# A change to a kernel

A Trainium2 kernel in Tile. Each change is traced through the code before it is run; then its result is given, and at the end why.

## The inputs

From the reference program:

~~~python
D_MODEL = 1024
BATCH = 1
SEQ = 256
DEPTH = 2
CHUNK = 64
Q_BLOCK = 128
N_BRANCH = 4
BRANCH_WIDTH = 512
SC_WIDTH = 512
SC_CONV_LEN = 3
CF_WIDTH = 512
CF_CONV_LEN = 31
MLA_HEADS = 8
MLA_NOPE = 64
MLA_ROPE = 32
MLA_V = 64
MLA_Q_RANK = 256
MLA_KV_RANK = 128
ROPE_THETA = 10000.0
SB_HEADS = 8
SB_HEAD_DIM = 64
D_FF = 3584
N_EXPERTS = 8
TOP_K = 2
N_DENSE = (DEPTH + 1) // 2
N_MOE = DEPTH // 2
DN_ALPHA = (2 * DEPTH) ** 0.25
DN_BETA = (8 * DEPTH) ** -0.25
LN_EPS = 1e-5
RMS_EPS = 1e-6
IN_SIZES = (
    3 * SC_WIDTH,
    2 * CF_WIDTH,
    MLA_Q_RANK,
    MLA_KV_RANK,
    MLA_ROPE,
    3 * SB_HEADS * SB_HEAD_DIM,
    N_BRANCH * D_MODEL,
)
IN_COLS = sum(IN_SIZES)
kernel_name = "hybrid_gated_conv_mla_stickbreak_moe"
_drawn_inputs = setup_inputs
def setup_inputs(seed: int = 0) -> dict:
    key = jax.random.key(seed)
    ks = jax.random.split(key, 32)
    L = DEPTH
    D = D_MODEL
    def nrm(i, shape, scale):
        return jax.random.normal(ks[i], shape, jnp.float32) * scale
    x = nrm(0, (BATCH, SEQ, D), 1.0)
    offsets = jax.random.randint(ks[1], (BATCH, 1), 0, 4 * SEQ)
    positions = (offsets + jnp.arange(SEQ)[None, :]).astype(jnp.int32)
    return {
        'x': x,
        'positions': positions,
        'w_in': nrm(2, (L, D, IN_COLS), D ** -0.5),
        'b_gate': nrm(3, (L, N_BRANCH * D), 0.02),
        'sc_conv': nrm(4, (L, SC_CONV_LEN, SC_WIDTH), SC_CONV_LEN ** -0.5),
        'cf_conv': nrm(5, (L, CF_CONV_LEN, CF_WIDTH), CF_CONV_LEN ** -0.5),
        'cf_conv_bias': nrm(6, (L, CF_WIDTH), 0.02),
        'cf_ln_g': 1.0 + nrm(7, (L, CF_WIDTH), 0.02),
        'cf_ln_b': nrm(8, (L, CF_WIDTH), 0.02),
        'mla_q_norm': 1.0 + nrm(9, (L, MLA_Q_RANK), 0.02),
        'mla_w_uq': nrm(10, (L, MLA_Q_RANK, MLA_HEADS * (MLA_NOPE + MLA_ROPE)), MLA_Q_RANK ** -0.5),
        'mla_kv_norm': 1.0 + nrm(11, (L, MLA_KV_RANK), 0.02),
        'mla_w_ukv': nrm(12, (L, MLA_KV_RANK, MLA_HEADS * (MLA_NOPE + MLA_V)), MLA_KV_RANK ** -0.5),
        'w_branch': nrm(13, (L, N_BRANCH, BRANCH_WIDTH, D), BRANCH_WIDTH ** -0.5 * DN_BETA),
        'w_out': nrm(14, (L, D, D), D ** -0.5 * DN_BETA),
        'ln_mix_g': 1.0 + nrm(15, (L, D), 0.02),
        'ln_mix_b': nrm(16, (L, D), 0.02),
        'ln_ffn_g': 1.0 + nrm(17, (L, D), 0.02),
        'ln_ffn_b': nrm(18, (L, D), 0.02),
        'ffn_w_gate': nrm(19, (N_DENSE, D, D_FF), D ** -0.5),
        'ffn_w_up': nrm(20, (N_DENSE, D, D_FF), D ** -0.5),
        'ffn_w_down': nrm(21, (N_DENSE, D_FF, D), D_FF ** -0.5 * DN_BETA),
        'router_w': nrm(22, (N_MOE, D, N_EXPERTS), D ** -0.5),
        'exp_w_gate': nrm(23, (N_MOE, N_EXPERTS, D, D_FF), D ** -0.5),
        'exp_w_up': nrm(24, (N_MOE, N_EXPERTS, D, D_FF), D ** -0.5),
        'exp_w_down': nrm(25, (N_MOE, N_EXPERTS, D_FF, D), D_FF ** -0.5 * DN_BETA),
    }
def setup_inputs(seed=0):
    import zlib
    import numpy as np
    out = dict(_drawn_inputs(seed))
    spreads = {}
    factors = {'b_gate': 8.0,
     'cf_conv_bias': 8.0,
     'cf_ln_g': 8.0,
     'cf_ln_b': 8.0,
     'mla_q_norm': 8.0,
     'mla_kv_norm': 8.0}
    for name, (base, spread) in spreads.items():
        noise = np.random.default_rng([zlib.crc32(name.encode()), seed]).standard_normal(out[name].shape)
        drawn = base * np.exp(spread * noise) if base else spread * noise
        out[name] = jnp.asarray(drawn.astype(out[name].dtype))
    for name, factor in factors.items():
        out[name] = (out[name] * factor).astype(out[name].dtype)
    return out
~~~

## The kernel

This version passes the check below. Parts that the changes do not touch are left out, as marked.

~~~python
import math
from collections import deque
import numpy as np
import concourse.bass as bass
import concourse.tile as tile
from concourse import mybir
F32 = mybir.dt.float32
F32R = mybir.dt.float32r
BF16 = mybir.dt.bfloat16
I32 = mybir.dt.int32
AF = mybir.ActivationFunctionType
OP = mybir.AluOpType
AX = mybir.AxisListType
ET = mybir.EngineType
PSUM = bass.MemoryType.PSUM
D = 1024
S = 256
KD = D // 128
DEPTH = 2
# ... lines 20 to 22 left out
DFF = 3584
FT = DFF // 128
FC = DFF // 512
NE = 8
ALPHA = float((2 * DEPTH) ** 0.25)
LN_EPS, RMS_EPS = 1e-5, 1e-6
CB = 16
# ... lines 30 to 34 left out
V_QN, V_KN, V_LMG, V_LMB, V_LFG, V_LFB, NV = 180, 182, 183, 191, 199, 207, 215
K_FREQ, K_SIGN, K_LNE, K_RMSE, K_HPI, K_LNE4, K_LNEA, NK = 0, 1, 2, 3, 4, 5, 6, 8
def _mixer_plan(l):
    w = ("w_in", l)
    p = []
    def unit(name, cols, src=w, k=KD):
# ... lines 41 to 53 left out
    for i in range(2):
        hs = range(4 * i, 4 * i + 4)
# ... lines 56 to 65 left out
    for pos, n in enumerate(BR_ORDER):
# ... lines 67 to 71 left out
        if pos == 0:
# ... lines 73 to 76 left out
            p.append(("sbv", "M", w, KD, np.arange(SB0 + 1024, SB0 + 1536)))
# ... lines 78 to 80 left out
def _plan():
    p = _mixer_plan(0)
    fg, fu = ("ffn_w_gate", 0), ("ffn_w_up", 0)
    p.append(("head", "K", [fg, fu] * 2, KD, [np.arange(j * 128, j * 128 + 128) for j in (0, 0, 1, 1)]))
    for j in range(2, FT):
        c = np.arange(j * 128, j * 128 + 128)
        p.append(("fg", "S", fg, KD, c))
        p.append(("fu", "S", fu, KD, c))
    for d in range(8):
# ... lines 90 to 99 stand in the diff
    return p
def _blocks(item):
    _, mode, _, k, cols = item
    return 32 if mode == "R" else k * len(cols) if mode == "K" else k * len(cols) // 128
# ... lines 104 to 109 stand in the diff
    pos = 0
    def put(blocks):
        nonlocal pos
        n = blocks.shape[0]
        i = 0
        while i < n:
            c, o = divmod(pos, CB)
            m = min(CB - o, n - i)
            w[c, :, o:o + m, :] = blocks[i:i + m].transpose(1, 0, 2)
            pos += m
            i += m
    def source(src):
        m = a[src[0]]
        for j in src[1:]:
            m = m[j]
        return m
    def take(src, cols):
        m = source(src)
        if np.array_equal(cols, np.arange(cols[0], cols[0] + len(cols))):
            return m[:, cols[0]:cols[0] + len(cols)]
        return np.concatenate([m[:, j:j + 1] for j in cols], axis=1)
    for _, mode, src, k, cols in PLAN:
        if mode == "R":
            r = source(src)[cols * 512:(cols + 1) * 512]
# ... lines 134 to 141 left out
def _pack_vectors(a):
    out = np.empty((DEPTH, 128, NV), np.float32)
# ... lines 144 to 159 left out
def _constants():
    k = np.zeros((128, NK), np.float32)
    f = 1.0 / (np.float32(10000.0) ** (np.arange(16, dtype=np.float32) * np.float32(2.0 / ROPE)))
    k[:, K_FREQ] = np.tile(f.astype(np.float32), 8)
    k[:, K_SIGN] = np.tile(np.repeat(np.float32([-1.0, 1.0]), 16), 4)
    k[:, K_LNE] = LN_EPS
    k[:, K_LNE4] = 4 * LN_EPS
    k[:, K_LNEA] = LN_EPS / ALPHA ** 2
# ... lines 168 to 174 stand in the diff
        self.nc, self.w = nc, w
        self.raw, self.hi, self.lo = raw, hi, lo
# ... lines 177 to 183 stand in the diff
        self.loaded, self.split, self.pos, self.item = m
    def load(self, n=CB):
        if self.loaded < NBLK:
            c, o = divmod(self.loaded, CB)
            s = slice(o * 128, (o + n) * 128)
            self.nc.sync.dma_start(self.raw[(c + 1) % RAW_BUFS][:, s], self.w[c][:, s])
# ... lines 190 to 196 stand in the diff
            self.nc.scalar.activation(h, r, AF.Copy)
            self.nc.vector.tensor_tensor(lo, r, h.bitcast(F32), OP.subtract)
# ... lines 199 to 204 stand in the diff
    def take(self, n=1):
        c, o = divmod(self.pos, CB)
        assert o + n <= CB
        ahead = self.pos // self.grain * self.grain + self.look * CB + self.grain
        self.prepare(max(self.pos + n, min(ahead, self.limit, max(2 * CB, 2 * self.pos + RAMP))))
        self.pos += n
        s = slice(o * 128, (o + n) * 128)
        return self.hi[c % HL_BUFS][:, s], self.lo[c % HL_BUFS][:, s]
def trunk(tc, xt_d, pos_d, w_d, vec_d, rw_d, rows_d, cst_d, out):
    nc = tc.nc
    V, A, P, G = nc.vector, nc.scalar, nc.tensor, nc.gpsimd
    with tc.tile_pool(name="const", bufs=1) as cp, \
            tc.tile_pool(name="xp", bufs=1) as xp, \
# ... lines 218 to 225 stand in the diff
            nc.sync.dma_start(x0[:, 2 * i:2 * i + 2], xt_d[:, 2 * i:2 * i + 2])
            st.load(4)
        st.load(8)
        st.load(8)
        kc = cp.tile([128, NK], F32, name="kc")
        nc.sync.dma_start(kc, cst_d)
        vec = cp.tile([128, DEPTH, NV], F32, name="vec")
        nc.sync.dma_start(vec, vec_d.rearrange("l p v -> p l v"))
# ... lines 234 to 237 left out
        rw = cp.tile([128, KD, NE], F32, name="rw")
        nc.sync.dma_start(rw, rw_d)
        while st.loaded < (RAW_BUFS - 1) * CB:
            st.load()
        def split_to(h, lo, src):
            A.activation(h, src, AF.Copy)
            V.tensor_tensor(lo, src, h.bitcast(F32), OP.subtract)
        xs = [xp.tile([128, KD, S], F32R, name=n) for n in ("xh", "xl")]
        for i in range(4):
            split_to(*(t[:, 2 * i:2 * i + 2] for t in xs), x0[:, 2 * i:2 * i + 2])
            st.prepare(4 * i + 4, 4)
        st.load()
        xh, xl = ([t[:, j] for j in range(KD)] for t in xs)
# ... lines 251 to 253 left out
        G.iota(jp, pattern=[[1, 128]], base=0, channel_multiplier=-1)
        ident = cp.tile([128, 128], F32, name="ident")
        V.tensor_scalar(ident, jp, 0.0, None, op0=OP.is_equal)
        low = cp.tile([128, 128], F32, name="low")
        V.tensor_scalar(low, jp, 0.0, None, op0=OP.is_lt)
        upp = cp.tile([128, 128], F32, name="upp")
        V.tensor_scalar(upp, jp, 0.0, None, op0=OP.is_gt)
# ... lines 261 to 267 left out
        small = {n: cp.tile([128] + d, t, name=n) for n, d, t in (
# ... lines 269 to 273 left out
        iota = cp.tile([128, 128], F32, name="iota")
        G.iota(jp, pattern=[[1, 128]], base=0, channel_multiplier=0)
# ... lines 276 to 311 left out
                    (xp.tile([128, KD, S], F32R, name="xh"), xp.tile([128, KD, S], F32R, name="xl"))]
# ... lines 313 to 333 left out
        def unit(name, rh, rl, k, pool, late=None):
            tick(k)
            st.begin(name)
            ps = pool.tile([128, S], F32, name="A")
            for i in range(k):
                if late and i == k - 3:
                    late()
                wh, wl = st.take()
# ... lines 342 to 345 left out
        def first_units(n, rh, rl, pool):
            st.begin("head")
            ps = [pool.tile([128, S], F32, name="A") for _ in range(n)]
            for i in range(KD):
                for p in ps:
                    wh, wl = st.take()
# ... lines 352 to 362 left out
        def residual_units(name, rh, rl, k, X, pa, pt, bp, tp, l, g0, b0, al, eps):
# ... lines 364 to 368 left out
            def center(j):
                V.tensor_tensor(C[j], C[j], mu, OP.subtract)
# ... lines 371 to 373 left out
            def add_sums(j):
# ... lines 375 to 377 left out
                elif j > 1:
# ... lines 379 to 386 left out
                tail_sums(5)
                tail_sums(6)
            sq = {}
            for j in range(KD):
# ... lines 391 to 397 stand in the diff
                if j > 3:
                    V.tensor_tensor(C[j], C[j], ps, OP.add)
                else:
                    V.scalar_tensor_tensor(C[j], C[j], al, ps, op0=OP.mult, op1=OP.add)
                if j == 1:
                    G.tensor_tensor(s1, C[0], C[1], OP.add)
                elif j == 2:
                    part = pt.tile([128, S], F32, name="T")
                    P.matmul(part, ones, s1, start=True, stop=True)
                    A.activation(mu, part, AF.Copy, scale=1.0 / 256)
                    A.activation(rs[:, :1], kc[:, eps:eps + 1], AF.Ln)
                elif j == 3:
# ... lines 410 to 413 left out
                elif j == 4:
                    center(3)
                    for i in (3, 4):
                        square(i)
                        add_sums(i)
                elif j > 4 and j < 7:
# ... lines 420 to 426 stand in the diff
                V.tensor_tensor(C[j], C[j], mu, OP.subtract)
            V.scalar_tensor_tensor(m2, t2, 1.0 / D, m2, op0=OP.mult, op1=OP.subtract)
            A.activation(rs, m2, AF.Ln, bias=kc[:, eps:eps + 1])
# ... lines 430 to 433 left out
            def mult(j):
                V.tensor_tensor(C[j], C[j], rs, OP.mult)
                A.activation(nh[j], C[j], AF.Identity, scale=vec[:, l, g0 + j:g0 + j + 1],
                             bias=vec[:, l, b0 + j:b0 + j + 1])
            mult(0)
            for j in range(KD):
# ... lines 440 to 443 left out
                V.tensor_scalar(C[j], C[j], vec[:, l, g0 + j:g0 + j + 1], vec[:, l, b0 + j:b0 + j + 1],
                                op0=OP.mult, op1=OP.add)
                V.tensor_tensor(nl[j], C[j], nh[j].bitcast(F32), OP.subtract)
            return nh, nl
        def residual_tokens(name, rh, rl, k, X, mp, pa, pb, pt, al):
            R = {n: small[n] for n in small}
# ... lines 450 to 452 left out
            for i, c in enumerate((V_LMG, V_LMB)):
                G.tensor_tensor(R["rgb"][:, i], rw, vec[:, 1, c:c + KD, None].to_broadcast([128, KD, NE]), OP.mult)
            V.memset(lg, 0.0)
            def toks(j):
                for t in range(2):
                    ts = slice(t * 128, t * 128 + 128)
                    P.transpose(raw[j // 4][t][:, j % 4 * 128:j % 4 * 128 + 128], C[j][:, ts], ident)
# ... lines 460 to 462 left out
            for j in range(KD):
                ps = unit(name, rh, rl, k, pa)
                if j == 0:
                    h = pb.tile([128, 2, 512], F32, name="B")
                    raw = [[h[:, 0], h[:, 1]], [pt.tile([128, 512], F32, name="T") for _ in range(2)]]
                    lp = pt.tile([128, 2, NE], F32, name="T")
                    P.matmul(lp, ones, lg, start=True, stop=False, skip_group_check=True)
                V.scalar_tensor_tensor(C[j], C[j], al, ps, op0=OP.mult, op1=OP.add)
# ... lines 471 to 477 stand in the diff
                    sp = pa.tile([128, 2, NE], F32, name="A")
                    P.matmul(sp, ones, R["rsum"], start=True, stop=True)
                    V.tensor_copy(R["gbs"], sp)
                elif j == 5:
                    for t in range(2):
                        V.bn_stats(R["sts"][:, t, 0], raw[0][t])
                elif j == 6:
                    A.activation(rs[:, :1], kc[:, K_LNE4:K_LNE4 + 1], AF.Sqrt)
            toks(KD - 1)
            for t in range(2):
                V.bn_stats(R["sts"][:, t, 1], raw[1][t])
# ... lines 489 to 491 left out
            A.activation(rs, mv[:, :, 1], AF.Sqrt, bias=kc[:, K_LNE4:K_LNE4 + 1])
            def wide(a):
                return a[:, :, None].to_broadcast([128, 2, NE])
            def both(a):
                return a[:, None, :].to_broadcast([128, 2, NE])
            V.tensor_tensor(tmp, both(R["gbs"][:, 0]), wide(mu), OP.mult)
            V.tensor_tensor(lg, lp, tmp, OP.subtract)
# ... lines 499 to 501 left out
            nh = xp.tile([128, 2, D], F32R, name="xh")
            nl = xp.tile([128, 2, D], F32R, name="xl")
            parts = [(b, t, slice(b * 512, b * 512 + 512)) for b in range(2) for t in range(2)]
# ... lines 505 to 523 left out
            pp = pa.tile([128, 3, NE], F32, name="A")
# ... lines 525 to 533 left out
            V.tensor_copy(R["cnt"], pp[:, 2])
            V.tensor_scalar(R["big"], pp[:, 2], 192.5, None, op0=OP.is_gt)
# ... lines 536 to 541 left out
        def mixer(l, xh, xl, hl):
            def v1(c):
                return vec[:, l, c:c + 1]
            with tc.tile_pool(name=f"mp{l}", bufs=1) as mp, tc.tile_pool(name=f"mt{l}", bufs=2) as mt, \
                    tc.tile_pool(name=f"pa{l}", bufs=3, space=PSUM) as pa, \
                    tc.tile_pool(name=f"pb{l}", bufs=1, space=PSUM) as pb, \
                    tc.tile_pool(name=f"pt{l}", bufs=3, space=PSUM) as pt:
                def plain(name, k=KD, rh=xh, rl=xl):
                    return unit(name, rh, rl, k, pa)
# ... lines 551 to 587 left out
                def pair(names, k, dst, rh, rl):
                    src = []
# ... lines 590 to 602 left out
                def moving(name, dst, rh, rl, k):
                    tick(4 * k)
                    st.begin(name)
                    ps = [pa.tile([128, 512], F32, name="A") for _ in range(2)]
                    for i in range(k):
                        wh, wl = st.take(4)
# ... lines 609 to 615 left out
                def pipeline(stages, offs, period, n):
                    last = period * (n - 1) + offs[-1]
# ... lines 618 to 623 left out
                def stick():
                    h_, l_ = branch_tiles(3)
                    sbq, sbk, sbv = sb
                    Z, L, N = {}, {}, {}
# ... lines 628 to 683 left out
                def latent():
# ... lines 685 to 689 left out
                    Z, M, E, T = {}, {}, {}, {}
                    def scores(u):
                        s = Z[u] = pb.tile([128, 2, 512], F32, name="B")
                        parts = ((slice(0, 128), slice(0, 128), slice(0, 128)),
# ... lines 694 to 730 left out
                    def turn(u):
                        pT = T[u] = mp.tile([128, 2, 384], F32, name="at1")
                        for i in range(2):
                            t = pt.tile([128, 384], F32, name="T")
                            for b in range(3):
                                P.transpose(t[:, b * 128:b * 128 + 128], E[u][:, i, b * 128:b * 128 + 128], ident)
                            A.activation(pT[:, i], t, AF.Copy)
# ... lines 738 to 818 left out
                for pos, n in enumerate(BR_ORDER):
# ... lines 820 to 824 left out
                        mhl = [[mp.tile([128, 4, S], F32R, name=f"b{c}{i}") for i in (1, 2)] for c in "hl"]
# ... lines 826 to 848 left out
                    if pos == 0:
# ... lines 850 to 854 left out
                        for i in range(4):
                            A.activation(sb[1][:, i], plain("sbk"), AF.Copy)
                        moving("sbv", sb[2], xh, xl, KD)
                        owners[3] = stick()
                        lanes[0].append(owners[3])
                if not hl:
                    return residual_tokens("out", mh, ml, KD, X, mp, pa, pb, pt, 2 * ALPHA)
                return residual_units("out", mh, ml, KD, X, pa, pt, mp, mt, l, V_LMG, V_LMB, 2 * ALPHA, K_LNE4)
        def dense_ffn(l, xh, xl):
            with tc.tile_pool(name="fp", bufs=1) as fp, tc.tile_pool(name="ft", bufs=2) as ft, \
                    tc.tile_pool(name="fpa", bufs=6, space=PSUM) as pa, \
                    tc.tile_pool(name="fpt", bufs=2, space=PSUM) as pt:
                hh = fp.tile([128, FT, S], F32R, name="hh")
                hl_ = fp.tile([128, FT, S], F32R, name="hl")
                hhs, hls = ([t[:, i] for i in range(FT)] for t in (hh, hl_))
                X = fp.tile([128, KD, S], F32, name="X")
                for j in range(KD):
                    rejoin(j, X, xh, xl)
                head = first_units(4, xh, xl, pa)
                for j in range(FT):
                    g = head[2 * j] if j < 2 else unit("fg", xh, xl, KD, pa)
                    s = ft.tile([128, S], F32, name="s")
                    A.activation(s, g, AF.Silu)
                    u = head[2 * j + 1] if j < 2 else unit("fu", xh, xl, KD, pa)
                    V.tensor_tensor(s, s, u, OP.mult)
                    split_to(hh[:, j], hl_[:, j], s)
# ... lines 881 to 913 stand in the diff
        def start_acc():
            for t in range(2):
                G.tensor_tensor(acc[:, t], xth[:, t].bitcast(F32), xtl[:, t].bitcast(F32), OP.add)
                G.tensor_tensor(acc[:, t], acc[:, t], rows[:, 0], OP.mult)
                G.tensor_tensor(acc[:, t], acc[:, t], rows[:, 1], OP.add)
        def weights():
            V.tensor_tensor(wt[:, 1], mx[:, 1], mx[:, 0], OP.subtract)
# ... lines 921 to 928 left out
        def one_hot(p):
            for t in range(2):
                V.tensor_tensor(disp[p % 2][:, t], iota[:, None, :].to_broadcast([128, 2, 128]),
                                posm[:, t, 2 * p:2 * p + 2, None].to_broadcast([128, 2, 128]), OP.is_equal)
        def features(ps, k, dst, act=False):
            g, b = (vec[:, 1, c + k:c + k + 1] for c in (V_LMG, V_LMB))
            if act:
                A.activation(dst, ps, AF.Identity, scale=g, bias=b)
            else:
# ... lines 938 to 1170 stand in the diff
        for t, n, s in sorted(halves, key=lambda h: h[1]):
            V.bn_stats(sts[:, t, n], acc[:, t, s])
        for t in range(2):
            V.bn_aggr(mv[:, t], sts[:, t])
        A.activation(rs, mv[:, :, 1], AF.Sqrt, bias=kc[:, K_LNEA:K_LNEA + 1])
        V.reciprocal(rs, rs)
        nmr = ep.tile([128, 2], F32, name="nmr")
        V.scalar_tensor_tensor(nmr, mv[:, :, 0], -1.0, rs, op0=OP.mult, op1=OP.mult)
        for i, (t, n, s) in enumerate(halves):
            a = acc[:, t, s]
            if i == 1:
                V.tensor_scalar(a, a, mv[:, t, 0:1], rs[:, t:t + 1], op0=OP.subtract, op1=OP.mult)
            else:
                A.activation(a, a, AF.Identity, scale=rs[:, t:t + 1], bias=nmr[:, t:t + 1])
        for i, (t, n, s) in enumerate(halves):
# ... lines 1186 to 1189 left out
def kernel(**inputs):
    import concourse.bacc as bacc
    from concourse.bass_utils import run_bass_kernel_spmd
    a = {k: np.asarray(v) for k, v in inputs.items()}
# ... lines 1194 to 1210 left out
~~~

## The check

Each version is built for the chip and then run in the instruction-level simulator with its race detector on. The run must end, and the outputs must be finite and agree with the reference within bounds. A version can fail by a data race, a semaphore race, a deadlock, NaN or inf, wrong values, a read of memory that it has not written, or a refusal by the build. The simulator fills memory that was never written with NaN and refuses most reads of bytes that still belong to an earlier tile. Tile gives a tile its slot at its first write; tiles of one tag take their slots in the order in which the code first writes them, while other ready work may be reordered; a deadlock over slots is found when the kernel is built. The race detector takes semaphore waits and drains, with what follows from them, as order. Queue order serves between TensorE's matmuls and transposes, except in the row-tile case below; on another engine it does not order a compute instruction's write after an earlier compute instruction's read, whatever the distance. It also counts as data races, when nothing orders them, two engines on one PSUM bank and 32-partition quadrant, reads included; two matmuls from different row tiles of one tiling mode into one bank and quadrant; and two Pool instructions in which different Q7 cores both read or both write the same 16 partitions, the cores being counted from each operand's start partition. A wait on an engine's compute instruction covers its earlier compute instructions. Most reads of SBUF or PSUM bytes last written under another tensor's name are refused, padding included.

## Change 1, to the kernel above

~~~diff
--- before.py
+++ after.py
@@ -90,10 +90,10 @@
         p.append(("fd", "S", ("ffn_w_down", 0), FT, np.arange(d * 128, d * 128 + 128)))
     p += _mixer_plan(1)
     for e in range(NE):
+        wg, wu = ("exp_w_gate", 0, e), ("exp_w_up", 0, e)
         for i in range(FC):
-            c = np.arange(i * 512, i * 512 + 512)
-            p.append(("eg", "M", ("exp_w_gate", 0, e), KD, c))
-            p.append(("eu", "M", ("exp_w_up", 0, e), KD, c))
+            c = [np.arange(i * 512 + j * 128, i * 512 + j * 128 + 128) for j in range(4)]
+            p.append(("egu", "K", [wg] * 4 + [wu] * 4, KD, c + c))
             if i:
                 p.append(("ed", "R", ("exp_w_down", 0, e), 4, i - 1))
         p.append(("ed", "R", ("exp_w_down", 0, e), 4, FC - 1))
@@ -104,6 +104,7 @@
 PLAN = _plan()
 NBLK = sum(_blocks(i) for i in PLAN)
 NCH = NBLK // CB
+NDENSE = sum(_blocks(i) for i in PLAN if i[0] not in ("egu", "ed"))
 assert NBLK == NCH * CB
 def _pack_weights(a):
     w = np.empty((NCH, 128, CB, 128), np.float32)
@@ -168,7 +169,7 @@
     k[:, K_RMSE] = RMS_EPS
     k[:, K_HPI] = math.pi / 2
     return k
-RAW_BUFS, HL_BUFS = 5, 4
+RAW_BUFS, HL_BUFS, MORE_BUFS = 5, 4, 9
 PB, RAMP = 4, 0
 class Stream:
     def __init__(self, nc, w, raw, hi, lo):
@@ -177,7 +178,7 @@
         self.loaded = self.split = self.pos = self.item = 0
         self.look = 2
         self.grain = PB
-        self.limit = NBLK
+        self.limit = NDENSE
     def mark(self):
         return self.loaded, self.split, self.pos, self.item
     def back(self, m):
@@ -190,7 +191,7 @@
             self.loaded += n
     def prepare(self, b, n=0):
         n = n or self.grain
-        while self.split < min(b, NBLK):
+        while self.split < min(b, NDENSE):
             c, o = divmod(self.split, CB)
             ts = self.raw[(c + 1) % RAW_BUFS], self.hi[c % HL_BUFS], self.lo[c % HL_BUFS]
             r, h, lo = (t[:, o * 128:(o + n) * 128] for t in ts)
@@ -199,6 +200,21 @@
             self.split += n
             if o + n == CB:
                 self.load()
+    def widen(self, more):
+        c = self.pos // CB
+        self.first, self.limit = c, NBLK
+        self.ring = [self.raw[(c + 1 + i) % RAW_BUFS] for i in range(RAW_BUFS)] + more
+        self.refill()
+    def plain(self, n):
+        c, o = divmod(self.pos, CB)
+        assert o + n <= CB
+        self.pos += n
+        return self.ring[(c - self.first) % len(self.ring)][:, o * 128:(o + n) * 128]
+    def refill(self):
+        while self.loaded < min(NBLK, (self.pos // CB + len(self.ring)) * CB):
+            c = self.loaded // CB
+            self.nc.sync.dma_start(self.ring[(c - self.first) % len(self.ring)], self.w[c])
+            self.loaded += CB
     def begin(self, name):
         assert PLAN[self.item][0] == name, (PLAN[self.item], name)
         self.item += 1
@@ -218,8 +234,10 @@
             tc.tile_pool(name="ring", bufs=1) as ring, \
             tc.manual_schedule():
         raws = [ring.tile([128, CB * 128], F32, name=f"raw{i}") for i in range(RAW_BUFS)]
-        whis = [ring.tile([128, CB * 128], F32R, name=f"whi{i}") for i in range(HL_BUFS)]
-        wlos = [ring.tile([128, CB * 128], F32R, name=f"wlo{i}") for i in range(HL_BUFS)]
+        parts = tc.tile_pool(name="parts", bufs=1)
+        hl = parts.__enter__()
+        whis = [hl.tile([128, CB * 128], F32R, name=f"whi{i}") for i in range(HL_BUFS)]
+        wlos = [hl.tile([128, CB * 128], F32R, name=f"wlo{i}") for i in range(HL_BUFS)]
         x0 = raws[0].rearrange("p (k s) -> p k s", k=KD)
         st = Stream(nc, w_d, raws, whis, wlos)
         for i in range(4):
@@ -391,7 +409,7 @@
                 if j > 3:
                     V.scalar_tensor_tensor(C[j], C[j], al, mu, op0=OP.mult, op1=OP.subtract)
                 if j == 5:
-                    st.limit = (st.pos + (KD - 5) * k - 1) // CB * CB + 2 * CB
+                    st.limit = min(NDENSE, (st.pos + (KD - 5) * k - 1) // CB * CB + 2 * CB)
                 elif j == 7:
                     t1, t2 = (pt.tile([128, S], F32, name="T") for _ in range(2))
                 ps = unit(name, rh, rl, k, pa, early_sums if j == 7 else None)
@@ -420,7 +438,7 @@
                     square(j)
             square(7)
             tail_sums(7)
-            st.limit = NBLK
+            st.limit = NDENSE
             A.activation(m2, t1, AF.Square, scale=1.0 / D)
             A.activation(mu, t1, AF.Copy, scale=1.0 / D)
             def shift(j):
@@ -471,7 +489,7 @@
                 if j:
                     toks(j - 1)
                 if j == 5:
-                    st.limit = (st.pos + 2 * k - 1) // CB * CB + 2 * CB
+                    st.limit = NDENSE
                 if j == 2:
                     V.tensor_reduce(R["rsum"], R["rgb"].rearrange("p a k e -> p a e k"), AX.X, OP.add)
                 elif j == 3:
@@ -881,33 +899,33 @@
                 return residual_units("fd", hhs, hls, FT, X, pa, pt, fp, ft, l, V_LFG, V_LFB, ALPHA, K_LNE)
         xh, xl = mixer(0, xh, xl, True)
         xh, xl = dense_ffn(0, xh, xl)
-        moe(tc, st, xp, mixer(1, xh, xl, False), small, iota, ident, split_to, rows_d, vec, kc, out)
+        tokens = mixer(1, xh, xl, False)
+        parts.__exit__(None, None, None)
+        moe(tc, st, xp, tokens, small, iota, ident, split_to, rows_d, vec, kc, out)
 def moe(tc, st, xp, tokens, small, iota, ident, split_to, rows_d, vec, kc, out):
     nc = tc.nc
     V, A, P, G = nc.vector, nc.scalar, nc.tensor, nc.gpsimd
     xth, xtl, wide = tokens
     cnt, posm, comb, oh, mx, wt, tmp = (small[n] for n in ("cnt", "posm", "comb", "oh", "mx", "wt", "tmp8"))
-    with tc.tile_pool(name="ep", bufs=1) as ep, tc.tile_pool(name="eb", bufs=1, space=PSUM) as eb:
+    with tc.tile_pool(name="more", bufs=1) as more, tc.tile_pool(name="ep", bufs=1) as ep, \
+            tc.tile_pool(name="eb", bufs=1, space=PSUM) as eb:
+        st.widen([more.tile([128, CB * 128], F32, name=f"more{i}") for i in range(MORE_BUFS)])
         ENGINES = [ET.PE, ET.Activation, ET.DVE, ET.SP]
         bank = [eb.tile([128, 512], F32, name=f"b{i}") for i in range(8)]
         acc = ep.tile([128, 2, D], F32, name="acc")
         rows = ep.tile([128, 2, D], F32, name="rows")
         ys = [ep.tile([128, 2, 512], F32R, name=nm) for nm in ("yh", "yl")]
-        hx = ep.tile([128, 2, 512], F32, name="hx")
-        h, h2 = hx[:, 0], hx[:, 1]
-        hT = [[ep.tile([128, 512], F32R, name=f"hT{c}{i}") for c in "hl"] for i in range(2)]
-        tu = ep.tile([64, 512], F32, name="tu")
-        xe = [[ep.tile([128, KD, 128], F32R, name=f"x{c}{i}") for c in "hl"] for i in range(3)]
-        xe2 = [ep.tile([128, KD, 128], F32R, name=f"xe2{i}") for i in range(2)]
+        ys2 = [ep.tile([128, 2, 512], F32R, name=nm) for nm in ("y2h", "y2l")]
+        h, h2, u1, u2, u3 = (ep.tile([128, 512], F32, name=nm) for nm in ("h", "h2", "u1", "u2", "u3"))
+        hs = [ep.tile([128, 4, 256], F32, name=f"hs{i}") for i in range(2)]
+        xs = [ep.tile([128, KD, 128], F32, name=f"xs{i}") for i in range(3)]
+        xs2 = ep.tile([128, KD, 128], F32, name="xs2")
         disp = [ep.tile([128, 2, 2, 128], F32R, name=f"disp{i}") for i in range(2)]
-        xfs = [ep.tile([128, 2, 2, 128], F32, name=f"xf{i}") for i in range(2)]
         dt = [ep.tile([128, 2, 128], F32R, name=f"dt{i}") for i in range(2)]
-        half = ep.tile([128, 128], F32, name="half")
         key = ep.tile([128, 128], F32, name="key")
         d2 = ep.tile([128, 2, 128], F32R, name="d2")
         dt2 = ep.tile([128, 2, 128], F32R, name="dt2")
-        counts = [nc.values_load(cnt[0:1, e:e + 1], engines=ENGINES, min_val=0,
-                                 max_val=S) for e in range(NE)]
+        counts = [nc.values_load(cnt[0:1, e:e + 1], engines=ENGINES, min_val=0, max_val=S) for e in range(NE)]
         def load_rows(i):
             A.dma_start(rows, bass.AP(tensor=rows_d.tensor, offset=rows_d.offset + i * D,
                                       ap=[[0, 128], [D, 2], [1, D]]))
@@ -938,233 +956,249 @@
                 V.tensor_scalar(dst, ps, g, b, op0=OP.mult, op1=OP.add)
         def gather(p, banks):
             for q in range(4):
-                ps = banks[q].rearrange("p (d j c) -> p d j c", d=2, j=2)
+                ps = banks[q % len(banks)].rearrange("p (d j c) -> p d j c", d=2, j=2)
                 for d in range(2):
                     k = 2 * q + d
                     for i, src in enumerate((xth, xtl)):
                         for t in range(2):
                             P.matmul(ps[:, d], src[:, t, k * 128:k * 128 + 128], disp[p % 2][:, t],
                                      start=i == t == 0, stop=i == t == 1)
-                xf = xfs[q % 2]
+                yield
                 for j in range(2):
                     for d in range(2):
-                        features(ps[:, d, j], 2 * q + d, xf[:, j, d], p > 0)
-                yield
-                for j in range(2):
-                    hi, lo = (x[:, 2 * q:2 * q + 2] for x in xe[(2 * p + j) % 3])
-                    split_to(hi, lo, xf[:, j])
+                        features(ps[:, d, j], 2 * q + d, xs[(2 * p + j) % 3][:, 2 * q + d], p > 0 or j > 0)
                 yield
         def turn_dispatch(dst, src, ps):
             ps = ps[:, :256].rearrange("p (t c) -> p t c", t=2)
             for t in range(2):
                 P.transpose(ps[:, t], src(t).bitcast(F32), ident)
             A.activation(dst, ps, AF.Copy)
-        V.tensor_scalar(half, iota, 64.0, 64.0, op0=OP.is_ge, op1=OP.mult)
-        def turn_h(src, ps):
-            for b in range(4):
-                P.transpose(ps[:, b * 128:b * 128 + 128], src[:, b * 128:b * 128 + 128], ident)
         def add(t, e, ps, ns=(0, 1)):
             for p, n in zip(ps, ns):
                 s = slice(n * 512, n * 512 + 512)
                 V.scalar_tensor_tensor(acc[:, t, s], p, comb[:, t, e:e + 1], acc[:, t, s],
                                        op0=OP.mult, op1=OP.add)
-        def scatter(e, t, banks, ns=(0, 1)):
+        def scatter(e, t, banks, ns=(0, 1), d=None, y=None):
+            d, y = d or dt[e % 2], y or ys
             for p, n in zip(banks, ns):
-                P.matmul(p, dt[e % 2][:, t], ys[0][:, n], start=True, stop=False)
-                P.matmul(p, dt[e % 2][:, t], ys[1][:, n], start=False, stop=True)
+                P.matmul(p, d[:, t], y[0][:, n], start=True, stop=False)
+                P.matmul(p, d[:, t], y[1][:, n], start=False, stop=True)
             add(t, e, banks, ns)
-        def mm3(ps, sh, sl, wh, wl, first, last):
-            P.matmul(ps, sh, wh, start=first, stop=False)
-            P.matmul(ps, sl, wh, start=False, stop=False)
-            P.matmul(ps, sh, wl, start=False, stop=last)
-        def proj(name, e, ps, hooks):
-            st.begin(name)
-            used = []
-            hi, lo = xe[e % 3]
-            for k in range(KD):
-                w = st.take(4)
-                used.append(w)
-                mm3(ps, hi[:, k], lo[:, k], *w, k == 0, k == KD - 1)
-                for f in hooks.get(k, ()):
-                    f()
-            return used
         def foresee(e):
             if e < NE:
                 tc.mark_branch_hint_location(f"expert{e}", "LikelyTaken", ENGINES)
-        def expert(e, v):
-            over = v > 1
-            gs = (bank[0], bank[0] if over else bank[2])
-            u, tb = bank[1], bank[1] if over else bank[3]
-            y, y2 = bank[4:6], bank[6:8]
-            g2, u2 = bank[2:4]
-            aux = (g2, u2) if over else y2
-            hT2 = [t.rearrange("p (f c) -> p f c", f=4) for t in hT[1]]
-            def mm2(groups):
-                for ps, a, b, (wh, wl), first, last in groups:
-                    P.matmul(ps, a, wh, start=first, stop=False)
-                    if v == 3:
-                        P.matmul(ps, b, wh, start=False, stop=False)
-                    P.matmul(ps, a, wl, start=False, stop=last)
-            def proj2(ps, used):
-                mm2([(ps, xe2[0][:, k], xe2[1][:, k], used[k], k == 0, k == KD - 1) for k in range(KD)])
-            def split2(d, src):
-                if v == 3:
-                    split_to(d[0], d[1], src)
+        def expert(e, fold, second):
+            x = xs[e % 3]
+            big, quad = second == 128, second == 32
+            width = 64 + (32 if quad else 0) if fold else 128
+            tb, y = bank[2], bank[3:5]
+            y2 = bank[6:8] if big else bank[5:7]
+            aux = bank[:1] if big else bank[2:3] if quad else bank[5:7]
+            half = [slice(0, 64), slice(64, 128)]
+            fin = e == NE - 1
+            def quarter(c):
+                return slice(32 * c, 32 * c + 32)
+            def two(ps, s, w, first, last):
+                for c in half:
+                    P.matmul(ps[c], s[:, c], w, start=first, stop=last)
+            def gather2():
+                if fold:
+                    V.tensor_copy(d2.rearrange("p t (c j) -> p t c j", c=4),
+                                  disp[e // 2 % 2][:, :, e % 2, None, 64:96].bitcast(F32)
+                                  .to_broadcast([128, 2, 4, 32]))
+                    return x[:, :, 64:96]
+                if quad:
+                    V.tensor_scalar(key.rearrange("p (c j) -> p c j", c=4),
+                                    iota[:, None, :32].to_broadcast([128, 4, 32]), 128.0, None, op0=OP.add)
                 else:
-                    A.activation(d[0][:, :, :64], src[:, :, :64], AF.Copy)
-                    V.tensor_tensor(d[0][:, :, 64:], src[:, :, :64], d[0][:, :, :64].bitcast(F32), OP.subtract)
-            def gather2():
-                V.tensor_scalar(key, iota, 128.0, None, op0=OP.add)
-                if v == 2:
-                    V.tensor_tensor(key, key, half, OP.subtract)
+                    V.tensor_scalar(key, iota, 128.0, None, op0=OP.add)
                 V.tensor_tensor(d2, key[:, None, :].to_broadcast([128, 2, 128]),
                                 posm[:, :, e:e + 1].to_broadcast([128, 2, 128]), OP.is_equal)
-                xf = hx.rearrange("p a (k c) -> p (a k) c", k=4)
-                ps = [bank[6 + k // 4][:, k % 4 * 128:k % 4 * 128 + 128] for k in range(KD)]
+                ps = [bank[6 + k // 4][:, k % 4 * 128:k % 4 * 128 + second] for k in range(KD)]
                 for k in range(KD):
                     for i, src in enumerate((xth, xtl)):
                         for t in range(2):
-                            P.matmul(ps[k], src[:, t, k * 128:k * 128 + 128], d2[:, t], start=i == t == 0,
-                                     stop=i == t == 1)
+                            P.matmul(ps[k], src[:, t, k * 128:k * 128 + 128], d2[:, t, :second],
+                                     start=i == t == 0, stop=i == t == 1)
                 for k in range(KD):
-                    features(ps[k], k, xf[:, k])
-                split2(xe2, xf)
+                    features(ps[k], k, xs2[:, k, :second])
+                return xs2[:, :, :second]
+            def up(i, hooks):
+                st.begin("egu")
+                w = []
+                for k in range(KD):
+                    first, last = k == 0, k == KD - 1
+                    w.append([st.plain(4) for _ in range(2)])
+                    if fold:
+                        for c, m in zip(half, w[k]):
+                            P.matmul(bank[0][c], x[:, k, :64], m, start=first, stop=last)
+                    else:
+                        for b, m in zip(bank, w[k]):
+                            two(b, x[:, k], m, first, last)
+                    if big:
+                        for b, m in zip((bank[2], bank[5]), w[k]):
+                            two(b, x2[:, k], m, first, last)
+                    if not quad:
+                        st.refill()
+                    for f in hooks.get(k, ()):
+                        f()
+                if quad:
+                    for k in range(KD):
+                        for c, m in enumerate(w[k]):
+                            q = quarter(2 * (k % 2) + c)
+                            P.matmul(bank[7][q], x2[:, k], m, start=k < 2, stop=k >= KD - 2)
+                    st.refill()
+            def act(i):
+                if fold:
+                    A.activation(h[:64], bank[0][:64], AF.Silu)
+                    A.activation(u1[:64], bank[0][64:], AF.Copy)
+                else:
+                    A.activation(h, bank[0], AF.Silu)
+                if quad:
+                    q = slice(64, 96) if fold else slice(0, 32)
+                    d, v = (h, u1) if fold else (h2, u2)
+                    near, far = (64, 0) if fold else (0, 64)
+                    A.activation(d[q], bank[7][far:far + 32], AF.Copy)
+                    V.tensor_tensor(d[q], d[q], bank[7][near:near + 32], OP.add)
+                    A.activation(v[q], bank[7][32:64], AF.Copy)
+                    A.activation(u3[q], bank[7][96:], AF.Copy)
+                    V.tensor_tensor(v[q], v[q], u3[q], OP.add)
+                    A.activation(d[q], d[q], AF.Silu)
+                elif big:
+                    A.activation(h2, bank[2], AF.Silu)
+            def mul(i):
+                if fold:
+                    V.tensor_tensor(h[:width], h[:width], u1[:width], OP.mult)
+                else:
+                    V.tensor_tensor(h, h, bank[1], OP.mult)
+                    if quad:
+                        V.tensor_tensor(h2[:32], h2[:32], u2[:32], OP.mult)
+                    elif big:
+                        V.tensor_tensor(h2, h2, bank[5], OP.mult)
+            def turn_block(src, n, ps, dst):
+                for b in range(4):
+                    P.transpose(ps[:, b * n:b * n + n], src[:n, b * 128:b * 128 + 128], ident[:n, :n])
+                A.activation(dst, ps[:, :4 * n].rearrange("p (f c) -> p f c", f=4), AF.Copy)
             def turn(i):
-                turn_h(h, tb)
-                split_to(*hT[0 if over else i % 2], tb)
-            def turn2():
-                turn_h(h2, u2)
-                split2(hT2, u2.rearrange("p (f c) -> p f c", f=4))
-            def silu(g):
-                A.activation(h, g, AF.Silu)
-                if v == 3:
-                    A.activation(h2, g2, AF.Silu)
-                elif v == 2:
-                    A.activation(h2[:64], g2[64:], AF.Copy)
-                    A.activation(h2[64:], g2[64:], AF.Silu)
-                    V.tensor_tensor(h2[:64], h2[:64], g2[:64], OP.add)
-            def silu2():
-                if v == 2:
-                    A.activation(h2[:64], h2[:64], AF.Silu)
-                    A.activation(tu, u2[64:], AF.Copy)
-            def mul():
-                V.tensor_tensor(h, h, u, OP.mult)
-                if v == 3:
-                    V.tensor_tensor(h2, h2, u2, OP.mult)
-                elif v == 2:
-                    V.tensor_tensor(tu, tu, u2[:64], OP.add)
-                    V.tensor_tensor(h2[:64], h2[:64], tu, OP.mult)
-            def evac(n):
-                split_to(ys[0][:, n], ys[1][:, n], y[n])
-            def down(i, hooks=None):
+                turn_block(h, width, bank[0] if big else tb, hs[i % 2][:, :, :width])
+                if not fold and second:
+                    turn_block(h2, second, bank[2] if big else bank[7], hs[i % 2][:, :, 128:128 + second])
+            def down(i, hooks):
                 st.begin("ed")
-                a, b = hT[0 if over else i % 2]
-                fin = e == NE - 1 and i == FC - 1
-                used = []
+                a = hs[i % 2]
+                first, last = i == 0, i == FC - 1
+                late = fin and last
+                w = []
                 def main(f, n):
-                    fs = slice(f * 128, f * 128 + 128)
-                    mm3(y[n], a[:, fs], b[:, fs], *used[f][n], i == 0 and f == 0, i == FC - 1 and f == 3)
+                    if fold:
+                        P.matmul(y[n][half[(f + n) % 2]], a[:, f, :64], w[f][n], start=first and f < 2,
+                                 stop=last and f > 1)
+                    else:
+                        two(y[n], a[:, f, :128], w[f][n], first and f == 0, last and f == 3)
+                    if big:
+                        two(y2[n], a[:, f, 128:], w[f][n], first and f == 0, last and f == 3)
                 for f in range(4):
-                    used.append([st.take(4) for _ in range(2)])
-                    if not fin:
+                    w.append([st.plain(4) for _ in range(2)])
+                    if not late:
                         for n in range(2):
                             main(f, n)
-                    for k in (hooks or {}).get(f, ()):
+                        if not quad:
+                            st.refill()
+                    for k in hooks.get(f, ()):
                         k()
-                if fin:
+                if late:
                     for n in range(2):
                         for f in range(4):
                             main(f, n)
                         evac(n)
-                        if n:
-                            for t in range(2):
-                                scatter(e, t, (bank[2 * t],), (0,))
-                return lambda: mm2([(y2[n], hT2[0][:, f], hT2[1][:, f], used[f][n], i == 0 and f == 0,
-                                     i == FC - 1 and f == 3) for f in range(4) for n in range(2)])
-            if over:
-                gather2()
+                if quad:
+                    c = 64 if fold else 128
+                    for n in range(2):
+                        for f in range(4):
+                            P.matmul(y2[n][quarter(f)], a[:, f, c:c + 32], w[f][n], start=first, stop=last)
+                st.refill()
+            def evac(n):
+                split_to(ys[0][:, n], ys[1][:, n], y[n])
+            x2 = gather2() if second else None
             bg = None
             for i in range(FC):
                 if i == FC - 1:
                     foresee(e + 1)
-                g = gs[i % 2]
-                wg = proj("eg", e, g, {3: [lambda: turn(i - 1)]} if i else {})
-                if over:
-                    if i:
-                        turn2()
-                    else:
-                        turn_dispatch(dt2, lambda t: d2[:, t], u2)
-                    proj2(g2, wg)
-                hooks = {0: [lambda: silu(g)]}
-                if e and i == (0 if over else 1):
+                hooks = {}
+                if i and not big:
+                    hooks[3] = [lambda: turn(i - 1)]
+                if e and i == 1:
                     for t in range(2):
-                        hooks[2 + 4 * t] = [lambda t=t: scatter(e - 1, t, y2)]
-                wu = proj("eu", e, u, hooks)
-                if over:
-                    proj2(u2, wu)
-                silu2()
+                        hooks.setdefault(1 + 4 * t, []).append(
+                            lambda t=t: scatter(e - 1, t, bank[6:8] if big else bank[5:7]))
+                up(i, hooks)
+                act(i)
                 if i == 3:
-                    turn_dispatch(dt[e % 2], lambda t: disp[e // 2 % 2][:, t, e % 2], aux[0])
+                    ds = disp[e // 2 % 2][:, :, e % 2]
+                    if fold:
+                        V.tensor_copy(ds[:, :, 64:], ds[:, :, :64].bitcast(F32))
+                    turn_dispatch(dt[e % 2], lambda t: ds[:, t], aux[0])
                 if (e, i) == (0, 1):
                     weights()
-                if i == 0:
-                    mul()
-                else:
-                    last = i == FC - 1
-                    more = down(i - 1, {0: [mul], 1: [lambda: turn(i)] if last and not over else []})
-                    if over:
-                        if last:
-                            turn(i)
-                        more()
+                mul(i)
+                if big:
+                    turn(i)
+                if second and i == 0:
+                    turn_dispatch(dt2, lambda t: d2[:, t], aux[0])
+                if i:
+                    down(i - 1, {2: [lambda: turn(i)]} if i == FC - 1 and not big else {})
                 if e % 2 == 1 and e + 1 < NE:
                     if i == 1:
                         one_hot(e // 2 + 1)
-                        bg = gather(e // 2 + 1, aux * 2)
+                        bg = gather(e // 2 + 1, aux)
                     if bg is not None and 2 <= i < 6:
                         next(bg, None)
                         next(bg, None)
-            if over:
-                turn2()
-            more = down(FC - 1)
-            if e < NE - 1:
+            down(FC - 1, {})
+            if fin:
+                for t in range(2):
+                    scatter(e, t, (bank[2 * t],), (0,))
+            else:
                 for n in range(2):
                     evac(n)
-            if over:
-                more()
-                y2s = [(hT[0][n], hT[1][n]) for n in range(2)]
+            if second:
                 for n in range(2):
-                    split_to(*y2s[n], y2[n])
-                for t, bs in enumerate((y2, (g2, u2))):
-                    for n in range(2):
-                        P.matmul(bs[n], dt2[:, t], y2s[n][0], start=True, stop=False)
-                        P.matmul(bs[n], dt2[:, t], y2s[n][1], start=False, stop=True)
-                    add(t, e, bs)
+                    split_to(ys2[0][:, n], ys2[1][:, n], y2[n])
+                for t, bs in enumerate((y2, (bank[2], bank[5] if big else bank[7]))):
+                    scatter(e, t, bs, d=dt2, y=ys2)
         one_hot(0)
         foresee(0)
-        st.limit = NBLK
-        st.prepare(st.pos // CB * CB + HL_BUFS * CB)
         for _ in gather(0, bank[4:8]):
             pass
         load_rows(0)
         start_acc()
-        st.grain = 8
         for e in range(NE):
-            mark = st.mark()
-            with tc.If(counts[e] > 128, label=f"expert{e}") as many:
-                with tc.If(counts[e] > 192) as most:
-                    expert(e, 3)
-                with most.Else():
-                    st.back(mark)
-                    expert(e, 2)
-            with many.Else():
+            mark, ends = st.mark(), set()
+            def version(*a):
                 st.back(mark)
-                expert(e, 1)
+                expert(e, *a)
+                ends.add(st.mark())
+            n = counts[e]
+            with tc.If(n > 64, label=f"expert{e}") as some:
+                with tc.If(n < 97) as few:
+                    version(True, 32)
+                with few.Else():
+                    with tc.If(n > 128) as many:
+                        with tc.If(n < 161) as most:
+                            version(False, 32)
+                        with most.Else():
+                            version(False, 128)
+                    with many.Else():
+                        version(False, 0)
+            with some.Else():
+                version(True, 0)
+            assert len(ends) == 1
             if e == 0:
                 load_rows(2)
         rs = ep.tile([128, 2], F32, name="rsd")
         A.activation(rs, kc[:, K_LNE:K_LNE + 2], AF.Sqrt)
-        for t in range(2):
-            scatter(NE - 1, t, (bank[2 * t + 1],), (1,))
+        for t, b in enumerate((1, 5)):
+            scatter(NE - 1, t, (bank[b],), (1,))
         mv = ep.tile([128, 2, 2], F32, name="mv")
         sts = ep.tile([128, 2, 2, 6], F32, name="bn")
         halves = [(t, n, slice(n * 512, n * 512 + 512)) for t in range(2) for n in range(2)]
~~~

### Trace

1. The hunks, in order.
- `_plan`: "eg"/"eu" become one "egu" item, mode "K", 8×8 = 64 blocks, gate 4 then up 4 per k.
- `NDENSE`: blocks before the expert items; `Stream.limit` and `prepare` are capped at it.
- `MORE_BUFS` = 9; new `widen`, `plain`, `refill` stream raw F32 weights through a 14-slot ring.
- `whis`/`wlos` move into pool `parts`, closed by hand before `moe`.
- Three `st.limit` lines.
- `moe`: pool `more`; new tiles `ys2`, `h`, `h2`, `u1`–`u3`, `hs`, `xs`, `xs2`, all F32 except `ys2`.
- `gather` writes `xs` directly; `scatter` gains `d`, `y`.
- `expert(e, fold, second)` is rewritten, with new bank roles and column tiles.
- Five versions under nested `tc.If`; the final scatter uses banks 1 and 5.

2. Ring addressing. Chunk c sat in `raw[(c + 1) % 5]`. With `first` = c0, `ring[i] = raw[(c0+1+i) % 5]`, so chunks c0 to c0+4, already loaded by `load`, are found where `plain` looks. `refill` runs to chunk c0+13, which is 14 slots. An up step takes 8 blocks: at k=0 pos%16 = 8, at k=1 pos%16 = 0, and only then is the chunk just consumed overwritten, after its matmuls. For `quad`, the refill waits until the second matmul pass over `w`. With `late`, it follows all `main` calls. An expert uses 7×(64+32) = 672 blocks, or 42 chunks, and every version ends on `st.refill()`, so `ends` holds one mark.

3. SBUF, per partition. Removed: 64 KiB of hi/lo, `hx` 4, `hT` 8, `tu` 2, `xe` 24, `xe2` 8, `xfs` 4, `half` 0.5, together 114.5 KiB. Added: `more` 72, `ys2` 8, five tiles 10, `hs` 8, `xs` 12, `xs2` 4, together 114 KiB. The MoE phase shrinks by 0.5 KiB. `parts` is closed while constant tiles are still allocated from pools opened earlier; how the builder places those is not in the printed lines.

4. Which versions run? 256 tokens × top-2 over 8 experts gives a mean count of 64. Versions `(True, 0)` and `(True, 32)` are therefore the ones expected to run; all five are built.

5. Version `(True, 0)`, banks: tb = 2, y = 3,4, aux = 5,6. `up` writes gate to `bank[0][0:64]` and up to `bank[0][64:128]`. The Trainium skill, "PSUM — Partial Sum Buffer", states that a `first_mm` clears bits only in the quadrants it writes, so the two groups are independent. `act` and `mul` bring both to partitions 0:64, and both inputs of `mul` start at 0. `turn` writes `hs[i%2][:, :, :64]`, which `main` reads. In `main`, `half[(f+n)%2]` gives n=0: f0 low, f1 high, f2 low, f3 high; `start` for f<2 opens each half once. The halves are summed by the scatter, because `V.tensor_copy(ds[:, :, 64:], ds[:, :, :64])` duplicates the dispatch at i=3. All 128 partitions of y are written before `evac`.

6. Ordering in that version. `turn(0)` runs in `up(1)` before `act(1)` rewrites `h`; `down(0)` follows. At i=6, `turn(6)` writes `hs[0]` while `down(5)` reads `hs[1]`. For e=1, `gather(1)` fills `xs[2]` and `xs[0]` while `x` is `xs[1]`; four trips × two `next` calls equal the eight yields. `dt[(e-1)%2]` is read at i=1 and `dt[e%2]` written at i=3, which are different tiles.

7. Version `(True, 32)`, gate and up for slots 64:96. `gather2` copies `disp[..., 64:96]` four times into `d2` before i=3 overwrites those columns. Quarters of `bank[7]`: k even gives gate q0, up q1; k odd gives gate q2, up q3; `start=k < 2` opens each. With fold, near = 64, far = 0, q = 64:96. `d[q]` receives q0, then `tensor_tensor(d[q], d[q], bank[7][64:96])` adds q2 on matching partitions. `v[q]` gets q1, `u3[q]` q3, both SBUF inputs starting at 64. `mul` covers `h[:96]`, `u1[:96]`, all written. `turn_block` fills 4×96 = 384 columns of bank 2. Tile serialises two engines on one bank tile.

8. Same version, `y2` = `bank[5:7]`. Is the `y2` accumulation disturbed? `down(0)` runs at i=1 with `start=first` on each quarter and the group stays open to `down(6)`. The deferred `scatter(e - 1, t, bank[5:7])` runs inside `up(1)` at k=1 and k=5, which is before `down(0)` in program order. Its `add` reads end before the first `y2` write. aux is `bank[2:3]`, so `gather` and `turn_dispatch` stay off banks 5 and 6, with `banks[q % 1]` evacuated between yields. The group is undisturbed.

9. End of that version. `split_to(ys2…, y2[n])` reads four written quarters; `dt2` carries four copies, so the scatter sums the f partials. It uses (5,6) for t=0 and (2,7) for t=1. For the last expert, `scatter(e, t, (bank[2*t],), (0,))` uses banks 0 and 2, then the final loop uses 1 and 5 for n=1.

10. Non-fold versions, as built. `(False, 32)`: near = 0, far = 64, q = 0:32; `key` is 128+j four times. `gather2` writes banks 6 and 7 before any group opens. `(False, 128)`: y2 = 6,7, second gate/up in 2 and 5, aux bank 0. `turn(1)` writes `hs[1]` before `down(0)` reads `hs[0]`. The scatter into 6,7 at i=1 precedes `down(0)`. The bank roles do not overlap an open group.

11. Legality. The new matmuls pair F32 with F32 (`xs`, `hs` against ring tiles); scatter and gather stay F32R with F32R. Outputs start at partitions 0, 32, 64, 96, and "TensorE: Matmul & The Clock Gate" in the Trainium skill allows those as column tile positions. All contractions use K=128 from partition 0, except the transposes `src[:n]` with n = 64, 96 or 32, also from partition 0. Each VectorE instruction takes at most one PSUM tensor. Partition-shifted ScalarE copies start on quadrant edges. The casting writes to F32R tiles are VectorE copies reading an F32 view.

12. First reads. `ring` tiles `more0`–`more8` are written by `refill` in `widen`. `xs` columns 0:128 are all written by `features`. `hs[..., 64:96]` is written when width = 96, the only fold case that reads it. `ys2` is written before its scatter, `dt2` at i=0. `wt` and `comb` come from `weights()` at (0,1), before the first `add` at e=1 or at the end of e=0.

13. Weighing. No printed line gives a certain fault. The riskiest new access is the refill DMA overwriting a ring slot across `tc.If` branches, together with `more` reusing the bytes of `parts`. The first is closed by `if not quad: st.refill()` standing after the matmuls that read the chunk, and by the matching `ends` mark. The remaining exposure is at build: the hand-closed pool and fp32 column-tiled matmuls, which the printed lines do not show refused. The forecast is a pass.

Verdict before the run: it passes the check (chance of passing: 62 in 100).

### Result

The version deadlocked.

~~~text
DeadlockException: Deadlock detected!
Tile xs2_10387 (needed by I-13679, InstActivation from kernel.py::954) is waiting for a slot of tag 'xs2' (without tag= or offset=, a tile's tag is its name) of pool 'ep' (bufs=1); all of that tag's slots are held by xs2_10388.
If the tiles on a line above must be live at the same time, raise bufs= for their tag or give some of them another tag.
  line 1241, in kernel: with tile.TileContext(nc) as tc:
~~~

## Trying a fix

Two tiles carry the tag `xs2`. In `moe`, `name=f"xs{i}"` over `range(3)` names its third tile `xs2`, and the change's next line creates another with `name="xs2"`. Pool `ep` has `bufs=1`, so they compete for one slot. By creation order, `xs2_10387` is `xs[2]` and `xs2_10388` the separate tile. `gather2` writes the latter first, in expert 0's non-fold second-block versions; later experts still use it, so its slot is not released. In expert 1, `gather(1, aux)` reaches `(2 * 1 + 0) % 3 = 2`, and the `A.activation` of `features` at line 954 (I-13679) waits. Line 1241 only closes the build. Both tiles must be live together, so a distinct name for the separate tile suffices. The other printed names in `ep`, including `dt0`, `dt1` and `dt2`, do not collide.

~~~diff
--- before.py
+++ after.py
@@ -920,5 +920,5 @@
         hs = [ep.tile([128, 4, 256], F32, name=f"hs{i}") for i in range(2)]
         xs = [ep.tile([128, KD, 128], F32, name=f"xs{i}") for i in range(3)]
-        xs2 = ep.tile([128, KD, 128], F32, name="xs2")
+        xs2 = ep.tile([128, KD, 128], F32, name="xsec")
         disp = [ep.tile([128, 2, 2, 128], F32R, name=f"disp{i}") for i in range(2)]
         dt = [ep.tile([128, 2, 128], F32R, name=f"dt{i}") for i in range(2)]
~~~

With tag `xsec`, each tile has its own slot, and no wait remains between `gather` and `gather2`. The slot costs 8 × 128 × 4 bytes, or 4 KiB per partition; the 114 KiB of step 3 already counted it, against 114.5 KiB removed. The hidden risks are the hand-closed `parts` pool and the accumulation groups in separate quadrants of a bank, which the run has not yet reached. The printed order supports both, so a pass is likelier than not. Chance of passing: 77 in 100.

The patched version passed the check.

The pass confirms that the separate name ends the wait and that no second fault lay behind it for the check; the patched version was not run on a chip. The patch cures the fault for the check, adds no order and gives up 4 KiB per partition. Renaming the three `xs` tiles would do as well. "Line 1241 only closes the build" tells half of it: its `with` statement opens the context, and the message names that line because the instructions are scheduled when the context is left. "No wait remains between `gather` and `gather2`" is too wide: the wait for a slot is gone, but where an expert's `gather` uses bank 6 (`aux` = `bank[5:7]`) and the next expert's `gather2` writes that bank, the ordinary wait on the bank remains.

## Why change 1 failed

The message gives the deciding rule: without `tag=` or `offset=`, a tile's tag is its name, and tiles of one tag share `bufs` slots, here the pool's. By the check's rules a tile takes its slot at its first write, so the order of creation did not decide who held it. Before the change the names came from `f"x{c}{i}"` and `f"xe2{i}"`, which cannot coincide.

On a chip. The build stops while the instructions are being ordered, so no program exists and nothing reaches a chip.

The trace in hindsight. No step compared the new tile names. Step 1 listed the new tiles by their Python variables, not by their `name=` strings. Step 3 then counted "`xs` 12, `xs2` 4", assuming four slots without expanding `f"xs{i}"`. The 114.5 KiB removed recounts correctly; the 114 KiB added and "shrinks by 0.5 KiB" hold only for the patched version, since in change 1 the shared slot makes them 110 KiB and 4.5 KiB. Step 4 noted "all five are built" and step 6 found `gather(1)` filling `xs[2]`; together with `gather2` these show the overlapping lifetimes. Step 12 never mentioned `xs2`. Step 13's "No printed line gives a certain fault" is therefore false, and its list of what is exposed at build leaves out the shared slot.

Step 11's last sentence is also false, without bearing on the result: `split_to` and `turn_dispatch` write F32R tiles by `A.activation` too, and `split_to` by a VectorE subtraction. The risks of step 13 (refill across branches, hand-closed pool, fp32 column tiles) stand unchanged in the patched version, which passed the check.

To carry over. When a change adds or renames tiles in a pool, expand every formatted `name=` into its literal strings and look for duplicates within that pool. Tiles of one tag, which without `tag=` or `offset=` is the name, share `bufs` slots; that deadlocks when more of them than `bufs` must be live at once, so compare their first write and last access over all branches that are built.
